# A change to a kernel

A Trainium2 kernel in raw Bass. Each change is traced through the code before it is run; then its result is given, and at the end why.

## The inputs

From the reference program:

~~~python
D_MODEL = 2048
BATCH = 1
SEQ = 512
DEPTH = 1
HEAD_DIM = 128
MIX_W = D_MODEL
RET_HEADS = (MIX_W // 2) // HEAD_DIM
RET_W = RET_HEADS * HEAD_DIM
RET_CHUNK = 128
DSA_HEADS = (MIX_W // 2) // HEAD_DIM
DSA_KV_HEADS = 2
DSA_W = DSA_HEADS * HEAD_DIM
DSA_KV_W = DSA_KV_HEADS * HEAD_DIM
IDX_HEADS = 16
IDX_DIM = 64
TOPK_MAX = 256
Q_BLOCK = 128
D_FF = 4 * D_MODEL
N_MOD = 6
IN_SPLITS = (RET_W, RET_W, RET_W, RET_W,
             DSA_W, DSA_KV_W, DSA_KV_W,
             IDX_HEADS * IDX_DIM, IDX_DIM, IDX_HEADS)
IN_WIDTH = sum(IN_SPLITS)
EPS = 1e-6
kernel_name = "hybrid_retention_dsa_adaln_block"
_drawn_inputs = setup_inputs
def setup_inputs(seed: int = 0) -> dict:
    key = jax.random.key(seed)
    ks = jax.random.split(key, 16)
    nrm = jax.random.normal
    f32 = jnp.float32
    return {
        "x": nrm(ks[0], (BATCH, SEQ, D_MODEL), f32),
        "c": nrm(ks[1], (BATCH, D_MODEL), f32),
        "w_ada": nrm(ks[2], (DEPTH, D_MODEL, N_MOD * D_MODEL), f32) * (0.5 * D_MODEL ** -0.5),
        "b_ada": nrm(ks[3], (DEPTH, N_MOD * D_MODEL), f32) * 0.01,
        "norm1_g": 1.0 + 0.02 * nrm(ks[4], (DEPTH, D_MODEL), f32),
        "norm2_g": 1.0 + 0.02 * nrm(ks[5], (DEPTH, D_MODEL), f32),
        "w_in": nrm(ks[6], (DEPTH, D_MODEL, IN_WIDTH), f32) * (D_MODEL ** -0.5),
        "ret_beta": 1.0 + 0.02 * nrm(ks[7], (DEPTH, RET_W), f32),
        "q_norm_g": 1.0 + 0.02 * nrm(ks[8], (DEPTH, HEAD_DIM), f32),
        "k_norm_g": 1.0 + 0.02 * nrm(ks[9], (DEPTH, HEAD_DIM), f32),
        "idx_k_norm_g": 1.0 + 0.02 * nrm(ks[10], (DEPTH, IDX_DIM), f32),
        "dsa_beta": 1.0 + 0.02 * nrm(ks[11], (DEPTH, DSA_W), f32),
        "w_out": nrm(ks[12], (DEPTH, MIX_W, D_MODEL), f32) * (MIX_W ** -0.5),
        "w_mlp1": nrm(ks[13], (DEPTH, D_MODEL, D_FF), f32) * (D_MODEL ** -0.5),
        "w_mlp2": nrm(ks[14], (DEPTH, D_FF, D_MODEL), f32) * (D_FF ** -0.5),
    }
def setup_inputs(seed=0):
    import zlib
    import numpy as np
    out = dict(_drawn_inputs(seed))
    spreads = {}
    factors = {'b_ada': 3.281,
     'norm1_g': 8.0,
     'norm2_g': 21.226,
     'ret_beta': 36.558,
     'q_norm_g': 8.0,
     'k_norm_g': 8.0,
     'idx_k_norm_g': 8.0,
     'dsa_beta': 25.912}
    for name, (base, spread) in spreads.items():
        noise = np.random.default_rng([zlib.crc32(name.encode()), seed]).standard_normal(out[name].shape)
        drawn = base * np.exp(spread * noise) if base else spread * noise
        out[name] = __import__('jax').numpy.asarray(drawn.astype(out[name].dtype))
    for name, factor in factors.items():
        out[name] = (out[name] * factor).astype(out[name].dtype)
    return out
~~~

## The kernel

This version passes the check below. Parts that the changes do not touch are left out, as marked.

~~~python
import math
import numpy as np
import concourse.bass as bass
from concourse import mybir
F32 = mybir.dt.float32
F32R = mybir.dt.float32r
ALU = mybir.AluOpType
ACT = mybir.ActivationFunctionType
P = 128
L = 512
D = 2048
NB = L // P
KT = D // P
FF = 4 * D
# ... lines 15 to 29 left out
HI, LO = 0, 1
PASSES = ((HI, HI), (HI, LO), (LO, HI))
# ... lines 32 to 39 left out
Q_SMALL, Q_IQ = 4 * U_SMALL, 4 * U_IQ
U_WO = U_LOOP + KV * PER_G
U_MLP = U_WO + 8
PER_C = 8
STEPS = FF // 1024
GR_DQ, GR_RG, GR_RQ, GR_RK, GR_RV = range(5)
Q_LOOP, Q_WO, Q_MLP = 4 * U_LOOP, 4 * U_WO, 4 * U_MLP
# ... lines 47 to 64 left out
def need(eng, sem, value):
    if isinstance(value, int) and value <= 0:
# ... lines 67 to 70 left out
        self.eng, self.sem, self.n = eng, sem, 0
# ... lines 72 to 79 left out
def build(nc, x, vecs, b_ada, consts, w_ada, w_in, w_out, w_mlp1, w_mlp2, out):
# ... lines 81 to 84 left out
    raw = at("raw", 65536, [P, 2, 4096])
    w_hi = at("w_hi", 98304, [P, 4, 1024], F32R)
    w_lo = at("w_lo", 114688, [P, 4, 1024], F32R)
    XR = 131072
    resid = at("resid", XR, [P, KT, L])
# ... lines 90 to 103 left out
    mod = small("mod", 6 * KT)
# ... lines 105 to 115 left out
    RC = RB + 4352 + 2048
# ... lines 117 to 150 left out
    mid = at("mid", RC, [P, 8, 2, L], F32R)
    relu = at("relu", RC + 32768, [P, 2, L])
    out_nat = at("out_nat", RC + 32768, [P, 2, L])
    sq = at("sq", RC + 36864, [P, 2, L])
    pj = nc.alloc_psum_tensor("pj", [P, 4, L], F32)
    pa = nc.alloc_psum_tensor("pa", [P, 4, L], F32)
# ... lines 157 to 160 left out
    sem = nc.alloc_semaphore
    const_landed, rows_landed = sem("const_landed"), sem("rows_landed")
    x_landed = [sem("x_landed0"), sem("x_landed1")]
    first_landed = [sem(f"first_landed{i}") for i in range(4)]
    ada_landed = [sem("ada_landed0"), sem("ada_landed1"), sem("ada_landed2")]
    raw_landed = [sem("raw_landed0"), sem("raw_landed1")]
    xT_stored, resid_landed = sem("xT_stored"), sem("resid_landed")
    ret_stored = [sem("ret_stored0"), sem("ret_stored1")]
    v_taken, nat_stored = sem("v_taken"), sem("nat_stored")
    ret_landed = [sem(f"ret_landed{i}") for i in range(3)]
    out_stored = [sem("out_stored0"), sem("out_stored1")]
    hi_done, lo_done, chunk_used = sem("hi_done"), sem("lo_done"), sem("chunk_used")
    proj_done, proj_free = sem("proj_done"), sem("proj_free")
    rows_turned, rows_taken = sem("rows_turned"), sem("rows_taken")
    half_set, silu_exp, silu_ready = sem("half_set"), sem("silu_exp"), sem("silu_ready")
    x_turned, x_taken = sem("x_turned"), sem("x_taken")
    x_squared = sem("x_squared")
    diag_ready, rstd_spread = sem("diag_ready"), sem("rstd_spread")
    ms_ready, rstd_ready = sem("ms_ready"), sem("rstd_ready")
    c_wide_ready = sem("c_wide_ready")
    first_used, first_taken = sem("first_used"), sem("first_taken")
    ada_added = sem("ada_added")
    mod_summed, mod_taken = sem("mod_summed"), sem("mod_taken")
# ... lines 184 to 199 left out
    added = sem("added")
    ss_ready, ss_summed = sem("ss_ready"), sem("ss_summed")
    t2_ready, h2_hi, h2_ready = sem("t2_ready"), sem("h2_hi"), sem("h2_ready")
    relu_done, sq_ready, mid_hi, mid_ready = sem("relu_done"), sem("sq_ready"), sem("mid_hi"), sem("mid_ready")
# ... lines 204 to 207 left out
    w1_v = w_mlp1.rearrange("(k p) n -> p k n", p=P)
    w2_v = w_mlp2.rearrange("(k p) n -> p k n", p=P)
    ada_v = w_ada.rearrange("(k p) n -> p k n", p=P)
    def unit_source(u):
# ... lines 212 to 217 left out
        elif u < U_WO:
            g, m = divmod(u - U_LOOP, PER_G)
            first_col = {GR_DQ: COL_DQ, GR_RG: COL_RG, GR_RQ: COL_RQ, GR_RK: COL_RK, GR_RV: COL_RV}[m // 2]
            k, col = 8 * (m % 2), first_col + 512 * g
        else:
            half_, v = divmod(u - U_WO, 4)
# ... lines 224 to 227 left out
    def raw_chunk(u, j):
        slot = raw[:, u % 2, :]
        if u <= U_SMALL:
            width = 4 * LATE if u == U_SMALL else EARLY
            return slot[:, width * j:width * j + width]
        if is_tiles(u):
            return slot.rearrange("p (k n) -> p k n", k=8)[:, :, P * j:P * j + P]
        return slot[:, 1024 * j:1024 * j + 1024]
    def split_chunk(w, u, j):
        if u <= U_SMALL:
            return w[:, j, 0:4 * LATE if u == U_SMALL else EARLY]
        if is_tiles(u):
            return w[:, j, :].rearrange("p (k n) -> p k n", k=8)
        return w[:, j, :]
# ... lines 242 to 266 left out
    ADA_AFTER, after = {}, 0
    for n in range(2, ADA_PIECES):
        after = max(after, ada_place(n)[2] - 1)
        ADA_AFTER.setdefault(after, []).append(n)
    block = nc.Block()
    with block:
        @block.sync
        def _(sp):
            def ada_piece(n):
                (sec, k), (b, _, freed) = divmod(n, 4), ada_place(n)
                if n == 0:
                    sp.wait_ge(first_used, 32)
                if n == ADA_EARLY[0]:
                    sp.wait_ge(xT_stored, 16)
                    sp.wait_ge(t_ready, KT)
                if n == ADA_LATE[0]:
                    sp.wait_ge(idx_done, len(ITEMS))
                need(sp, ada_added, freed)
                col = 2 * D + 512 * sec
                sp.dma_start(ada_rows[b][:], ada_v[:, 4 * k:4 * k + 4, col:col + 512]).then_inc(ada_landed[b], 16)
            def store(g, gr, tb):
                use = 8 * g + 4 * (gr - GR_RQ) + tb
                sp.wait_ge(stage_ready, use + 1)
                sp.dma_start(ret_dram[gr - 1, P * tb:P * tb + P, 512 * g:512 * g + 512],
                             stage[:, use % 2, :]).then_inc(ret_stored[use % 2], 16)
            def store_nat(kind, g, taken, count):
                sp.wait_ge(taken, count)
                sp.dma_start(ret_dram[kind, :, 512 * g:512 * g + 512].rearrange("(b p) n -> p b n", p=P),
                             nat[:]).then_inc(nat_stored, 16)
            def load_head(k):
                g = k // 4
                if k < 3:
                    sp.wait_ge(y_ready, HEADS)
                    sp.wait_ge(mod_taken, 8 + ADA_SUMS)
                else:
                    sp.wait_ge(z_ready, k - 2)
                for s in range(2):
                    sp.wait_ge(ret_stored[s], 64 * (g + 1))
                sp.wait_ge(nat_stored, 32 * (g + 1))
                for kind in range(4):
                    sp.dma_start(ret[:, k % 3, kind], ret_dram[kind, :, P * k:P * k + P]
                                 .rearrange("(b p) d -> p b d", p=P)).then_inc(ret_landed[k % 3], 16)
            def slot(q):
                if Q_LOOP <= q < Q_WO:
                    g, r = divmod(q - Q_LOOP, PER_GQ)
# ... lines 312 to 321 left out
            def after_unit(u):
                if u == U_WO - 1:
                    for k in range(3):
                        load_head(k)
                    sp.wait_ge(yd_ready, HEADS)
                    sp.wait_ge(xT_stored, 16)
                    sp.dma_start(resid[:], xT_dram).then_inc(resid_landed, 16)
                for k in {U_WO: (3,), U_WO + 1: (4, 5), U_WO + 2: (6, 7)}.get(u, ()):
                    load_head(k)
            def load_unit(u):
                need(sp, lo_done, 4 * (u - 1))
                rows, width = (4, EARLY) if u < U_SMALL else (KT, LATE) if u == U_SMALL else (8, 512)
                dst = raw[:, u % 2, 0:rows * width].rearrange("p (k n) -> p k n", k=rows)
                sp.dma_start(dst, unit_source(u)).then_inc(raw_landed[u % 2], 16)
            def first_piece(cc, t):
                sec, s = divmod(t, 4)
                need(sp, first_used, 8 * cc + t - 3)
                col = D * (1 - sec) + 512 * cc
                sp.dma_start(first[t % 4][:].rearrange("p (k n) -> p k n", k=4),
                             ada_v[:, 4 * s:4 * s + 4, col:col + 512]).then_inc(first_landed[t % 4], 16)
            sp.dma_start(con[:], consts).then_inc(const_landed, 16)
            for s in range(2):
                sp.dma_start(x_nat[:, s, :], x[P * s:P * s + P, :]).then_inc(x_landed[s], 16)
            for t in range(4):
                first_piece(0, t)
            for s in range(2):
                sp.wait_ge(x_turned, 4 * s + 4)
                sp.wait_ge(x_squared, s + 1)
                sp.dma_start(x_nat[:, s, :], x[P * (s + 2):P * (s + 3), :]).then_inc(x_landed[s], 16)
# ... lines 351 to 353 left out
            for cc in range(1, 4):
                for t in range(8):
                    if t == 4:
                        if cc == 1:
                            sp.wait_ge(x_turned, 16)
                            sp.wait_ge(x_squared, 4)
                        load_unit(cc)
                    first_piece(cc, t)
            load_unit(U_SMALL)
            ada_piece(0)
            sp.wait_ge(x_taken, 16)
            sp.dma_start(xT_dram, resid[:]).then_inc(xT_stored, 16)
            ada_piece(1)
            for u in range(U_IQ, U_MLP):
                load_unit(u)
                for q in range(4 * (u - 2), 4 * (u - 1)):
                    slot(q)
                after_unit(u - 2)
            with sp.Fori(0, STEPS) as c:
                for m in range(PER_C):
                    u = U_MLP + m
                    sp.wait_ge(lo_done, 4 * (u - 1) + 4 * PER_C * c)
                    if m < 4:
                        a, hf = divmod(m, 2)
                        src = w1_v[:, 8 * hf:8 * hf + 8, bass.ds(1024 * c + 512 * a, 512)]
                    else:
                        src = w2_v[:, bass.ds(8 * c, 8), 512 * (m - 4):512 * (m - 3)]
                    sp.dma_start(raw[:, u % 2, :].rearrange("p (k n) -> p k n", k=8),
                                 src).then_inc(raw_landed[u % 2], 16)
        @block.scalar
        def _(act):
            def split_hi(u, j, trip=0):
                need(act, chunk_used, 4 * (u - 1) + j + 1 + 4 * PER_C * trip)
                if j == 0:
                    act.wait_ge(raw_landed[u % 2], 16 * (u // 2 + 1) + 16 * (PER_C // 2) * trip)
                act.activation(split_chunk(w_hi, u, j), raw_chunk(u, j), ACT.Copy).then_inc(hi_done, 1)
            def take_first(cc, sec):
                act.wait_ge(first_used, 8 * cc + 4 * sec + 4)
                need(act, mod_summed, cc)
                act.activation((shift_part if sec else part_rows)[:], pa[:, 3, :], ACT.Copy).then_inc(first_taken, 1)
            def h_high(kt):
                act.wait_ge(t_ready, kt + 1)
                act.activation(h[:, kt, HI, :], tmp1[:, kt % 2, :], ACT.Identity,
                               bias=mod[:, kt:kt + 1]).then_inc(h_hi, 1)
# ... lines 398 to 410 left out
            def take_iq(tile, place, bank, q):
                act.wait_ge(chunk_used, q + 1)
# ... lines 413 to 416 left out
            def take_group(g, group, done):
                for tb in range(NB):
                    if tb < 3:
                        act.wait_ge(proj_done, 3 * (1 + group + 5 * g) + tb + 1)
                    else:
                        act.wait_ge(chunk_used, Q_LOOP + PER_GQ * g + 8 * group + 8)
# ... lines 423 to 429 left out
                    act.activation(nat[:, tb, :], pj[:, tb, :], ACT.Copy).then_inc(done, 1)
# ... lines 431 to 444 left out
            def before_split(q):
                if Q_LOOP <= q < Q_WO:
                    g, r = divmod(q - Q_LOOP, PER_GQ)
# ... lines 448 to 461 left out
            def slot(q):
# ... lines 463 to 467 left out
                if Q_IQ + 4 <= q < Q_LOOP:
                    j = q - Q_IQ - 4
                    take_iq(IQ_ORDER[4 + j], 4 + j, pj[:, j, :], q)
                for n in items_at(q + 1):
                    index_relu(n)
                if Q_LOOP <= q < Q_WO:
                    g, r = divmod(q - Q_LOOP, PER_GQ)
# ... lines 475 to 482 left out
                if q == Q_WO - 3:
                    act.wait_ge(chunk_used, Q_WO - 4)
                    act.wait_ge(y_ready, HEADS)
                    for t in range(HEADS):
                        act.activation(h[:, t, HI, :], y_raw[:, t, :], ACT.Copy).then_inc(yd_hi, 1)
# ... lines 488 to 499 left out
            def retention_hi(k):
                act.wait_ge(z_turned, k + 1)
                act.activation(h[:, 8 + k, HI, :], pa[:, 0, :], ACT.Copy,
# ... lines 503 to 505 left out
            for tb in range(NB):
# ... lines 507 to 515 left out
                for q in range(4):
                    act.wait_ge(x_turned, 4 * tb + q + 1)
                    act.activation(resid[:, 4 * q:4 * q + 4, P * tb:P * tb + P],
                                   pj[:, q, :].rearrange("p (k t) -> p k t", k=4), ACT.Copy).then_inc(x_taken, 1)
# ... lines 520 to 536 left out
            for j in range(4):
                split_hi(U_MLP, j)
            for kt in range(KT):
                act.wait_ge(t2_ready, kt + 1)
                act.activation(h[:, kt, HI, :], relu[:, kt % 2, :], ACT.Identity,
                               bias=mod[:, 48 + kt:49 + kt]).then_inc(h2_hi, 1)
            def relu_tile(n, c):
                a, j = divmod(n, 4)
                act.wait_ge(chunk_used, 4 * (U_MLP + 2 * a + 1) + j + 1 + 32 * c)
                if isinstance(c, int) and c == 0 and n < 2:
                    act.wait_ge(h2_ready, KT)
                else:
                    act.wait_ge(sq_ready, 8 * c + n - 1)
                act.activation(relu[:, n % 2, :], (pa if a else pj)[:, j, :], ACT.Relu).then_inc(relu_done, 1)
            def mid_high(n, c):
                act.wait_ge(sq_ready, 8 * c + n + 1)
                act.activation(mid[:, n, HI, :], sq[:, n % 2, :], ACT.Copy).then_inc(mid_hi, 1)
            def output(t):
                act.wait_ge(out_turned, t + 1)
                need(act, out_stored[t % 2], 16 * (t // 2))
                act.activation(out_nat[:, t % 2, :], (pa if t // 4 % 2 else pj)[:, t % 4, :],
# ... lines 558 to 561 left out
            def mlp_step(c, from_chunk, last=False):
                for qn in range(from_chunk, 32):
                    split_hi(U_MLP + qn // 4, qn % 4, c)
                    if 8 <= qn < 12 or 16 <= qn < 20:
                        n = qn - 8 if qn < 12 else qn - 12
                        relu_tile(n, c)
                        if n > 0:
                            mid_high(n - 1, c)
                        if n == 7:
                            mid_high(n, c)
                    if last and qn > 20:
                        output(qn - 21)
                if last:
                    for t in range(11, KT):
                        output(t)
            mlp_step(0, 4)
            with act.Fori(1, STEPS - 1) as c:
                mlp_step(c, 0)
            mlp_step(STEPS - 1, 0, last=True)
            for s in range(2):
# ... lines 582 to 589 stand in the diff
            def root(dst, src, width):
                powers[0] += 1
                pool.wait_ge(ms_ready, powers[0])
                pool.tensor_tensor(dst, src, half[:, 0:1].to_broadcast([P, width]), ALU.pow).then_inc(rstd_ready, 1)
            def slot(q):
                if q == Q_SMALL:
                    root(ms[:, 0:8], ms[:, 0:8], 8)
                if q == Q_IQ:
# ... lines 598 to 605 left out
            root(ms[:, 0:NB], ms[:, 0:NB], NB)
            for q in range(Q_SMALL):
                split_lo(q // 4, q % 4)
            for q in range(Q_SMALL, Q_MLP):
                split_lo(q // 4, q % 4)
                slot(q - 4)
            for j in range(4):
                split_lo(U_MLP, j)
# ... lines 614 to 622 stand in the diff
            dve.memset(half[:], -0.5).then_inc(half_set, 1)
            own.step(dve.memset(c_wide[:], 0.0))
            dve.wait_ge(rows_turned, 1)
            dve.tensor_copy(bias_cols[:], pa[:, 0, 0:96]).then_inc(rows_taken, 1)
            dve.wait_ge(rows_turned, 2)
            dve.tensor_copy(vec[:, 0:V_ROWS], pa[:, 1, 0:V_ROWS]).then_inc(rows_taken, 1)
            dve.wait_ge(rows_taken, 2)
            own.step(dve.tensor_scalar(q_gain[:, 0:1], vec[:, V_QG:V_QG + 1], float(P) ** -0.5, None, ALU.mult))
            dve.wait_ge(silu_exp, 1)
            own.link(dve.tensor_scalar(csilu[:, 1, :], csilu[:, 1, :], 1.0, None, ALU.add))
            own.link(dve.reciprocal(csilu[:, 1, :], csilu[:, 1, :]))
            dve.tensor_tensor(csilu[:, 0, :], csilu[:, 1, :], vec[:, V_C:V_C + KT], ALU.mult).then_inc(silu_ready, 1)
# ... lines 635 to 637 left out
            def take_mod(n):
                col = 2 * KT + 4 * n
                dve.wait_ge(mod_summed, 4 + n + 1)
                dve.tensor_tensor(mod[:, col:col + 4], pa[:, 3, 0:4], bias_cols[:, col:col + 4],
                                  ALU.add).then_inc(mod_taken, 1)
            def take_first_mods(cc):
                dve.wait_ge(mod_summed, cc + 1)
                for sec in range(2):
                    col = KT * (1 - sec) + 4 * cc
                    dve.tensor_tensor(mod[:, col:col + 4], pa[:, 3, 4 * sec:4 * sec + 4], bias_cols[:, col:col + 4],
                                      ALU.add).then_inc(mod_taken, 1)
            def spread(stat, diag, ready_count):
                dve.wait_ge(rstd_ready, ready_count)
                for tb in range(NB):
                    dve.tensor_scalar(diag[:, tb, :], ident, stat[:, tb:tb + 1], None, ALU.mult).then_inc(diag_ready, 1)
            def fold(kt0, which, scale_col, norm_row, count):
                own.link(dve.scalar_tensor_tensor(gain[:, which, kt0:kt0 + count],
                                                  mod[:, scale_col + kt0:scale_col + kt0 + count], 1.0,
                                                  vec[:, norm_row + kt0:norm_row + kt0 + count], ALU.add, ALU.mult))
            def modulate(kt, which, src, rstd, tmp, shift_col, ready, hi_sem, done, go):
                if go == 0:
                    need(dve, done, kt - 1)
                    dve.scalar_tensor_tensor(tmp[:, kt % 2, :], src[:, kt, :], gain[:, which, kt:kt + 1], rstd,
                                             ALU.mult, ALU.mult).then_inc(ready, 1)
                else:
                    dve.wait_ge(hi_sem, kt + 1)
                    dve.scalar_tensor_tensor(h[:, kt, LO, :], tmp[:, kt % 2, :], mod[:, shift_col + kt:shift_col + kt + 1],
                                             h[:, kt, HI, :].bitcast(F32), ALU.add, ALU.subtract).then_inc(done, 1)
            for cc in range(4):
                if cc == 0:
                    dve.wait_ge(x_squared, NB)
                    dve.tensor_scalar(ms[:, 0:NB], ms[:, 0:NB], 1.0 / D, EPS, ALU.mult, ALU.add).then_inc(ms_ready, 1)
# ... lines 670 to 676 left out
                for m in range(5):
                    kt = 4 * cc + m
                    if m < 4:
                        modulate(kt, 0, resid, rstd1[:], tmp1, 0, t_ready, h_hi, h_ready, 0)
                    if m > 0:
                        modulate(kt - 1, 0, resid, rstd1[:], tmp1, 0, t_ready, h_hi, h_ready, 1)
            def bank_ready(u_last, ni, b):
                if b < 3:
                    dve.wait_ge(proj_done, 3 * ni + b + 1)
                else:
                    dve.wait_ge(chunk_used, 4 * u_last + 4)
            def mean_square(src, n, width):
                places = L // width
                for i in range(n):
# ... lines 691 to 693 left out
                    own.step(dve.tensor_tensor_reduce(junk[:, at_:at_ + width], src(i), src(i), 1.0, 0.0, ALU.mult, ALU.add,
                                                      ms[:, i:i + 1]))
                own.wait()
                dve.tensor_scalar(ms[:, 0:n], ms[:, 0:n], 1.0 / width, EPS, ALU.mult, ALU.add).then_inc(ms_ready, 1)
            def take_small():
                for tb in range(NB):
                    dve.wait_ge(chunk_used, 4 * U_SMALL + 4)
                    own.step(dve.tensor_copy(ik_nat[:, tb, :], pj[:, tb, 0:IDX_DIM]))
                    dve.tensor_scalar(w_idx[:, tb, :], pj[:, tb, IDX_DIM:SMALL], (IDX_HEADS * IDX_DIM) ** -0.5, None,
                                      ALU.mult).then_inc(proj_free, 1)
# ... lines 704 to 706 left out
            def scale_small():
                dve.wait_ge(rstd_ready, 3)
                for tb in range(NB):
                    for twice in range(2):
                        dve.tensor_scalar(ik2[:, tb, twice, :], ik_nat[:, tb, :], ms[:, tb:tb + 1], None,
                                          ALU.mult).then_inc(ik_ready, 1)
            def take_kv():
                dve.wait_ge(xT_stored, 16)
                for tb in range(NB):
                    bank_ready(U_SMALL - 1, 0, tb)
                    own.step(dve.tensor_copy(k_nat[:, tb, :], pj[:, tb, 0:KV * P]))
                    dve.tensor_copy(v_nat[:, tb, :], pj[:, tb, KV * P:]).then_inc(proj_free, 1)
                own.wait()
                mean_square(lambda i: k_nat[:, i // 2, P * (i % 2):P * (i % 2) + P], 8, P)
            def scale_k():
                dve.wait_ge(rstd_ready, 2)
                for i in range(8):
                    k_i = k_nat[:, i // 2, P * (i % 2):P * (i % 2) + P]
                    dve.tensor_scalar(k_i, k_i, ms[:, i:i + 1], None, ALU.mult).then_inc(k_ready, 1)
            def take_kT():
                for g in range(KV):
                    dve.wait_ge(k_turned, g + 1)
                    dve.tensor_scalar(kT[:, g, :], pa[:, 1 + g, :], vec[:, V_KG:V_KG + 1], None,
                                      ALU.mult).then_inc(kT_ready, 1)
            def take_ikT():
                dve.wait_ge(ik_turned, 1)
                dve.tensor_scalar(ikT[:], pa[:, 0, :], vec[:, V_IG:V_IG + 1], None, ALU.mult).then_inc(ikT_ready, 1)
            def index_item(n):
                i, hh = ITEMS[n]
                dst = score[:, SCORE_AT[i]:SCORE_AT[i] + span(i)]
                src, w_col = stage[:, n % 2, 0:span(i)], w_idx[:, i, hh:hh + 1]
                dve.wait_ge(idx_taken, n + 1)
                if hh == 0:
                    dve.tensor_scalar(dst, src, w_col, None, ALU.mult).then_inc(idx_added, 1)
                else:
                    dve.wait_ge(idx_added, n)
                    dve.scalar_tensor_tensor(dst, src, w_col, dst, ALU.mult, ALU.add).then_inc(idx_added, 1)
            def topk_round(n):
                i, k = 1 + n // (TOPK // 8), n % (TOPK // 8)
                s_i = score[:, SCORE_AT[i]:SCORE_AT[i] + span(i)]
                if k == 0:
                    dve.wait_ge(idx_added, 24 + 8 * i)
                    own.link(dve.tensor_tensor(s_i[:, span(i) - P:], s_i[:, span(i) - P:], neg, ALU.add))
                own.link(dve.max(m8[:], s_i))
                own.link(dve.match_replace(s_i, m8[:], s_i, TAKEN))
                if k == TOPK // 8 - 1:
                    own.link(dve.tensor_scalar(masks[:, MASK_AT[i]:MASK_AT[i] + span(i)], s_i, 0.5 * (TAKEN + DROP),
                                               DROP, ALU.is_gt, ALU.mult))
            def mean_q(g):
                dve.wait_ge(q_squared, 16 * g + 16)
                dve.tensor_scalar(ms[:], ms[:], 1.0 / P, EPS, ALU.mult, ALU.add).then_inc(ms_ready, 1)
            def take_rotated(g, gr):
                dec = C_QDEC if gr == GR_RQ else C_KDEC
                for tb in range(NB):
                    use = 8 * g + 4 * (gr - GR_RQ) + tb
                    x3 = pj[:, tb, :].rearrange("p (h d two) -> p h d two", h=4, two=2)
# ... lines 763 to 769 left out
                    own.step(dve.tensor_tensor(s3[:, :, :, 0], x3[:, :, :, 0], cos, ALU.mult))
                    own.step(dve.tensor_tensor(s3[:, :, :, 1], x3[:, :, :, 0], sin, ALU.mult))
                    own.step(dve.tensor_tensor(r0, x3[:, :, :, 1], sin, ALU.mult))
                    dve.tensor_tensor(r1, x3[:, :, :, 1], cos, ALU.mult).then_inc(proj_free, 1)
                    own.wait()
                    own.step(dve.tensor_tensor(s3[:, :, :, 0], s3[:, :, :, 0], r0, ALU.subtract))
                    dve.wait_ge(proj_free, 8 + 16 * g + 4 * gr + tb + 1)
                    own.link(dve.tensor_tensor(s3[:, :, :, 1], s3[:, :, :, 1], r1, ALU.add))
                    sh = stage[:, use % 2, :].rearrange("p (h d) -> p h d", h=4)
                    d_ = con[:, dec + 8 * tb + 4 * g:dec + 8 * tb + 4 * g + 4].unsqueeze(2).to_broadcast([P, 4, P])
                    dve.tensor_tensor(sh, sh, d_, ALU.mult).then_inc(stage_ready, 1)
            def masked_logits(hd):
                for i in (0, 2, 1, 3):
                    bank, col = LOGIT_AT[i]
                    dve.wait_ge(logits_done, 3 * hd + bank + 1)
                    own.step(dve.tensor_tensor_reduce(
                        prob[:, MASK_AT[i]:MASK_AT[i] + span(i)], pa[:, bank, col:col + span(i)],
                        masks[:, MASK_AT[i]:MASK_AT[i] + span(i)], 1.0, -3.0e38, ALU.add, ALU.max, mx[:, i:i + 1]))
                own.wait()
                g, j = divmod(hd, PER_KV)
                dve.wait_ge(rstd_ready, 4 + g)
                dve.scalar_tensor_tensor(mx[:, 4:8], mx[:, 0:4], -1.0, q_rstd(j), ALU.mult,
                                         ALU.mult).then_inc(logits_ready, 1)
            def normalise(hd):
                dve.wait_ge(exp_done, 4 * hd + 4)
                own.link(dve.reciprocal(sums[:, 4:8], sums[:, 0:4]))
                for i in range(NB):
                    p_i = prob[:, MASK_AT[i]:MASK_AT[i] + span(i)]
                    dve.tensor_scalar(p_i, p_i, sums[:, 4 + i:5 + i], None, ALU.mult).then_inc(p_ready, 1)
            def take_y(hd):
                dve.wait_ge(pv_done, hd + 1)
                dve.tensor_scalar(y_raw[:, hd, :], pa[:, 3, :], vec[:, V_DB + hd:V_DB + hd + 1], None,
                                  ALU.mult).then_inc(y_ready, 1)
            def ada_add(n):
# ... lines 804 to 809 left out
                for i in range(4):
                    c_col = csilu[:, 0, 4 * (n % 4) + i:4 * (n % 4) + i + 1]
                    if n % 4 == 0 and i == 0:
                        last = dve.tensor_scalar(acc[:], ada_rows[b][:, i, :], c_col, None, ALU.mult)
                    else:
                        last = dve.scalar_tensor_tensor(acc[:], ada_rows[b][:, i, :], c_col, acc[:], ALU.mult, ALU.add)
# ... lines 816 to 819 left out
            for q in range(Q_WO):
# ... lines 821 to 836 left out
                if q >= Q_LOOP:
                    g, r = divmod(q - Q_LOOP, PER_GQ)
# ... lines 839 to 859 left out
            for t in range(HEADS):
                dve.wait_ge(yd_hi, t + 1)
                dve.tensor_tensor(h[:, t, LO, :], y_raw[:, t, :], h[:, t, HI, :].bitcast(F32),
                                  ALU.subtract).then_inc(yd_ready, 1)
            def add_out(v, last):
                t = v % KT
                dve.wait_ge(chunk_used, 4 * U_WO + v + 1)
                if v == 0:
                    dve.wait_ge(resid_landed, 16)
                if last:
                    dve.wait_ge(added, v - KT + 1)
                dve.scalar_tensor_tensor(resid[:, t, :], pj[:, t % 4, :], mod[:, 2 * KT + t:2 * KT + t + 1],
                                         resid[:, t, :], ALU.mult, ALU.add).then_inc(added, 1)
                if last:
                    dve.wait_ge(added, v + 1)
                    if t == 0:
                        own.link(dve.tensor_tensor(ss[:], resid[:, t, :], resid[:, t, :], ALU.mult))
                    elif t < KT - 1:
                        own.link(dve.tensor_tensor(sq[:, 0, :], resid[:, t, :], resid[:, t, :], ALU.mult))
                        if t < KT - 2:
                            own.link(dve.tensor_tensor(ss[:], ss[:], sq[:, 0, :], ALU.add))
                        else:
                            dve.tensor_tensor(ss[:], ss[:], sq[:, 0, :], ALU.add).then_inc(ss_ready, 1)
                    else:
                        dve.tensor_tensor(sq[:, 1, :], resid[:, t, :], resid[:, t, :], ALU.mult).then_inc(ss_ready, 1)
# ... lines 885 to 887 left out
            def ret_inner(k):
                dve.wait_ge(inner_done, k + 1)
                dve.tensor_tensor(innerT[:].rearrange("p (n c) -> p n c", n=NB),
                                  pa[:, 3, :].rearrange("p (n c) -> p n c", n=NB),
                                  causal.unsqueeze(1).to_broadcast([P, NB, P]), ALU.mult).then_inc(inner_ready, 1)
            def ret_norm(k):
# ... lines 894 to 900 left out
                dve.tensor_scalar(ms[:, 0:NB], bn2[:, :, 1], EPS, None, ALU.add).then_inc(ms_ready, 1)
                dve.wait_ge(rstd_ready, 6 + k)
                for n in range(NB):
                    own.step(dve.tensor_scalar(z[:, n, :], pa[:, 3, P * n:P * n + P], bn2[:, n, 0:1], ms[:, n:n + 1],
                                               ALU.subtract, ALU.mult))
                own.wait()
                dve.tensor_tensor(z[:], z[:], gate_e[k % 2][:].rearrange("p (b d) -> p b d", b=NB),
                                  ALU.mult).then_inc(z_ready, 1)
            def silu_gate(k):
                e = gate_e[k % 2][:]
                dve.wait_ge(rg_exp, k + 1)
                own.link(dve.tensor_scalar(e, e, 1.0, None, ALU.add))
                own.link(dve.reciprocal(e, e))
                own.link(dve.tensor_tensor(e, e, ret[:, k % 3, 0].rearrange("p b d -> p (b d)"), ALU.mult))
            def ret_low(k):
                dve.wait_ge(yr_hi, k + 1)
                dve.scalar_tensor_tensor(h[:, 8 + k, LO, :], pa[:, 0, :], vec[:, V_RB + k:V_RB + k + 1],
                                         h[:, 8 + k, HI, :].bitcast(F32), ALU.mult, ALU.subtract).then_inc(yr_ready, 1)
            silu_gate(0)
            for r in range(16):
                add_out(r, False)
                k, odd = divmod(r, 2)
# ... lines 923 to 934 left out
            for r in range(16, 32):
                add_out(r, True)
            dve.wait_ge(ss_summed, 1)
            dve.tensor_scalar(ms[:, 0:NB], pa[:, 2, 0:NB], 1.0 / D, EPS, ALU.mult, ALU.add).then_inc(ms_ready, 1)
            spread(ms, diag2, 14)
            dve.wait_ge(rstd_spread, 2)
            for kt in range(KT + 1):
                if kt < KT:
# ... lines 943 to 970 stand in the diff
                for n, (a, b) in enumerate(PASSES):
                    last = pe.matmul(dst, lhs[a], rhs[b], start=start and n == 0, stop=stop and n == 2)
                return last
            def turn(dst, src):
                return pe.transpose(dst, src, ident)
            def tokens_chunk(u, j, k0, is_first, is_last, freed, count, items=()):
                pe.wait_ge(lo_done, 4 * u + j + 1)
                for tb in range(NB):
                    if is_first and j == 0 and freed is not None:
                        pe.wait_ge(freed, count + tb + 1)
                    for kk in range(2):
                        kt = k0 + 2 * j + kk
                        cols = slice(512 * kk, 512 * kk + 512)
                        last = product(pj[:, tb, :], [h[:, kt, s, P * tb:P * tb + P] for s in (HI, LO)],
                                       [w_hi[:, j, cols], w_lo[:, j, cols]],
                                       is_first and j == 0 and kk == 0, is_last and j == 3 and kk == 1)
                    if is_last and j == 3 and tb < 3:
                        last.then_inc(proj_done, 1)
                    if tb == NB - 1:
                        last.then_inc(chunk_used, 1)
                    if tb % 2 == 0:
                        for n in items[tb:tb + 2]:
                            index_item(n)
            def features_chunk(q, src, k0, bank, start, stop, ready=None, count=0, trip=0, items=(), last_head=None):
                j = q % 4
                pe.wait_ge(lo_done, q + 1 + 32 * trip)
                for kk in range(8):
                    if ready is not None:
                        pe.wait_ge(ready, count + kk + 1)
                    last = product(bank, [w[:, j, P * kk:P * kk + P] for w in (w_hi, w_lo)],
                                   [src[:, k0 + kk, s, :] for s in (HI, LO)], start and kk == 0, stop and kk == 7)
                    if kk == 7:
                        last.then_inc(chunk_used, 1)
                    if last_head is not None and kk == 5:
                        ret_back(last_head)
                    if kk in (1, 3, 6):
# ... lines 1007 to 1010 left out
            def turn_x(tb):
                pe.wait_ge(x_landed[tb % 2], 16 * (tb // 2 + 1))
                for q in range(4):
                    need(pe, x_taken, 4 * tb + q - 3)
                    for m in range(4):
                        last = turn(pj[:, q, P * m:P * m + P], x_nat[:, tb % 2, P * (4 * q + m):P * (4 * q + m + 1)])
# ... lines 1017 to 1026 left out
            def silu_rows(src, s, start, stop):
                for i in range(4):
                    last = pe.matmul(pa[32 * i:32 * i + 32, 3, :], c_wide[:, 4 * s + i, :], src[i], start=start, stop=stop)
                return last
            def first_rows(cc, t):
                sec, s = divmod(t, 4)
# ... lines 1033 to 1048 left out
            def early_chunk(kt):
                j = kt % 4
                pe.wait_ge(h_ready, kt + 1)
                pe.wait_ge(lo_done, kt + 1)
                for tb in range(NB):
                    last = product(pj[:, tb, :], [h[:, kt, s, P * tb:P * tb + P] for s in (HI, LO)],
                                   [w_hi[:, j, 0:512], w_lo[:, j, 0:512]], kt == 0, kt == KT - 1)
                    if kt == KT - 1 and tb < 3:
                        last.then_inc(proj_done, 1)
                for t in range(IQ_EARLY):
                    cols = slice(512 + P * t, 512 + P * t + P)
                    last = product(pa[:, t, :], [w_hi[:, j, cols], w_lo[:, j, cols]],
                                   [h[:, kt, s, :] for s in (HI, LO)], kt == 0, kt == KT - 1)
                last.then_inc(chunk_used, 1)
# ... lines 1063 to 1086 left out
            for j in range(4):
                pe.wait_ge(lo_done, Q_SMALL + j + 1)
                if j == 0:
                    pe.wait_ge(mod_taken, 8)
                for kk in range(4):
                    cols = slice(LATE * kk, LATE * kk + P)
                    product(pa[:, 3, :], [w_hi[:, j, cols], w_lo[:, j, cols]],
                            [h[:, 4 * j + kk, s, :] for s in (HI, LO)], j == 0 and kk == 0, j == 3 and kk == 3)
                for tb in range(NB):
                    if j == 0:
                        pe.wait_ge(proj_free, tb + 1)
                    for kk in range(4):
                        cols = slice(LATE * kk + P, LATE * kk + LATE)
                        last = product(pj[:, tb, 0:SMALL],
                                       [h[:, 4 * j + kk, s, P * tb:P * tb + P] for s in (HI, LO)],
                                       [w_hi[:, j, cols], w_lo[:, j, cols]],
                                       j == 0 and kk == 0, j == 3 and kk == 3)
                last.then_inc(chunk_used, 1)
# ... lines 1105 to 1137 left out
            for q in range(Q_IQ, Q_LOOP):
                hf, j = divmod(q - Q_IQ, 4)
                if hf == 0:
                    pe.wait_ge(proj_free, 4 + j + 1)
                features_chunk(q, h, 8 * hf, pj[:, j, :], hf == 0, hf == 1, items=items_at(q))
# ... lines 1143 to 1157 left out
            def head_logits(hd):
                g, j = divmod(hd, PER_KV)
# ... lines 1160 to 1187 left out
            for q in range(Q_LOOP, Q_WO):
                g, r = divmod(q - Q_LOOP, PER_GQ)
                group, hf = r // 8, r % 8 // 4
# ... lines 1191 to 1194 left out
                tokens_chunk(q // 4, q % 4, 8 * hf, hf == 0, hf == 1, freed, count, items_at(q))
# ... lines 1196 to 1242 left out
            for r in range(32):
                half_, t = divmod(r, KT)
                if r >= 4:
                    pe.wait_ge(added, r - 3)
                if r < 4:
                    pe.wait_ge(v_taken, 4 + r + 1)
                features_chunk(4 * U_WO + r, h, 8 * half_, pj[:, t % 4, :], True, True,
                               (yd_ready if half_ == 0 else yr_ready) if t == 0 else None,
                               last_head=HEADS - 1 if r == KT else None)
                if r < 16:
                    k, odd = divmod(r, 2)
# ... lines 1254 to 1264 left out
            for part in range(2):
                pe.wait_ge(ss_ready, part + 1)
                for tb in range(NB):
                    cols = slice(P * tb, P * tb + P)
                    last = pe.matmul(pa[:, 2, tb:tb + 1], sq[:, 1, cols] if part else ss[:, cols], ones[:, 0:1],
# ... lines 1270 to 1272 left out
            def output(t):
                pe.wait_ge(added, 32 + KT * (STEPS - 1) + t + 1)
                for tb in range(NB):
                    last = turn((pa if t // 4 % 2 else pj)[:, t % 4, P * tb:P * tb + P], resid[:, t, P * tb:P * tb + P])
                last.then_inc(out_turned, 1)
            def first_unit():
                for kks, banks in (((0, 1, 2, 3), ()), ((4, 5, 6, 7), range(4))):
                    order = [(j, kk) for j in banks for kk in kks] if banks else [(j, kk) for kk in kks for j in range(4)]
                    for j, kk in order:
                        if kk == 0:
                            pe.wait_ge(lo_done, 4 * U_MLP + j + 1)
                        if j == 0:
                            pe.wait_ge(h2_ready, kk + 1)
                        last = product(pj[:, j, :], [w[:, j, P * kk:P * kk + P] for w in (w_hi, w_lo)],
                                       [h[:, kk, s, :] for s in (HI, LO)], kk == 0, False)
                        if kk == 7:
                            last.then_inc(chunk_used, 1)
            def mlp_step(c, final=False, first=False):
                if first:
                    first_unit()
                for m in range(1 if first else 0, 4):
                    a, hf = divmod(m, 2)
                    banks = pa if a else pj
                    for j in range(4):
                        if hf == 0:
                            pe.wait_ge(added, (24 if a == 0 else 28) + j + 1 + 16 * c)
                        features_chunk(4 * (U_MLP + m) + j, h, 8 * hf, banks[:, j, :], hf == 0, hf == 1,
                                       h2_ready if a == 0 and j == 0 else None, 8 * hf, c)
                for v in range(4):
                    banks = pa if v % 2 else pj
                    for j in range(4):
                        if v < 2:
                            pe.wait_ge(relu_done, 4 * v + j + 1 + 8 * c)
                        elif final:
                            pe.wait_ge(out_ready, 4 * (v - 2) + j + 1)
                        else:
                            pe.wait_ge(added, 32 + 4 * (v - 2) + j + 1 + 16 * c)
                        q = 4 * (U_MLP + 4 + v) + j
                        pe.wait_ge(lo_done, q + 1 + 32 * c)
                        for kk in range(8):
                            if v == 0 and j == 0:
                                pe.wait_ge(mid_ready, kk + 1 + 8 * c)
                            last = product(banks[:, j, :], [w[:, j, P * kk:P * kk + P] for w in (w_hi, w_lo)],
                                           [mid[:, kk, s, :] for s in (HI, LO)], kk == 0, kk == 7)
                        last.then_inc(chunk_used, 1)
                        if final and 4 * v + j > 0:
                            output(4 * v + j - 1)
                if final:
                    output(KT - 1)
            mlp_step(0, first=True)
            with pe.Fori(1, STEPS - 1) as c:
                mlp_step(c)
            mlp_step(STEPS - 1, final=True)
# ... lines 1326 to 1366 left out
~~~

## The check

Each version is built for the chip and then run in the instruction-level simulator with its race detector on. The run must end, and the outputs must be finite and agree with the reference within bounds. A version can fail by a data race, a semaphore race, a deadlock, NaN or inf, wrong values, a read of memory that it has not written, or a refusal by the build. The simulator fills memory that was never written with NaN and refuses most reads of bytes that still belong to an earlier tile. The race detector takes semaphore waits and drains, with what follows from them, as order. Queue order serves between TensorE's matmuls and transposes, except in the row-tile case below; on another engine it does not order a compute instruction's write after an earlier compute instruction's read, whatever the distance. It also counts as data races, when nothing orders them, two engines on one PSUM bank and 32-partition quadrant, reads included; two matmuls from different row tiles of one tiling mode into one bank and quadrant; and two Pool instructions in which different Q7 cores both read or both write the same 16 partitions, the cores being counted from each operand's start partition. A wait on an engine's compute instruction covers its earlier compute instructions. Most reads of SBUF or PSUM bytes last written under another tensor's name are refused, padding included.

## Change 1, to the kernel above

~~~diff
--- before.py
+++ after.py
@@ -582,8 +582,8 @@
                 act.wait_ge(out_stored[s], 16 * KT // 2)
         @block.gpsimd
         def _(pool):
-            def split_lo(u, j, trip=0):
-                pool.wait_ge(hi_done, 4 * u + j + 1 + 4 * PER_C * trip)
+            def split_lo(u, j):
+                pool.wait_ge(hi_done, 4 * u + j + 1)
                 pool.tensor_tensor(split_chunk(w_lo, u, j), raw_chunk(u, j), split_chunk(w_hi, u, j).bitcast(F32),
                                    ALU.subtract).then_inc(lo_done, 1)
             powers = [0]
@@ -614,9 +614,6 @@
             root(ms[:, 0:NB], ms[:, 0:NB], NB)
             for j in range(4, 32):
                 split_lo(U_MLP + j // 4, j % 4)
-            with pool.Fori(1, STEPS) as c:
-                for j in range(32):
-                    split_lo(U_MLP + j // 4, j % 4, c)
         @block.vector
         def _(dve):
             own = Steps(dve, dve_step)
@@ -943,28 +940,46 @@
                     modulate(kt, 1, resid, pa[:, 2, :], relu, 3 * KT, t2_ready, h2_hi, h2_ready, 0)
                 if kt > 0:
                     modulate(kt - 1, 1, resid, pa[:, 2, :], relu, 3 * KT, t2_ready, h2_hi, h2_ready, 1)
-            def mlp_step(c, last):
-                for n in range(9):
-                    if n < 8:
-                        dve.wait_ge(relu_done, 8 * c + n + 1)
-                        if n > 1:
-                            dve.wait_ge(mid_ready, 8 * c + n - 1)
-                        dve.tensor_tensor(sq[:, n % 2, :], relu[:, n % 2, :], relu[:, n % 2, :],
-                                          ALU.mult).then_inc(sq_ready, 1)
-                    if n > 0:
-                        dve.wait_ge(mid_hi, 8 * c + n)
-                        dve.tensor_tensor(mid[:, n - 1, LO, :], sq[:, (n - 1) % 2, :],
-                                          mid[:, n - 1, HI, :].bitcast(F32), ALU.subtract).then_inc(mid_ready, 1)
-                dve.wait_ge(mid_ready, 8 * c + 8)
-                dve.wait_ge(added, 32 + 16 * c)
-                for t in range(KT):
-                    v, j = divmod(t, 4)
-                    dve.wait_ge(chunk_used, 4 * (U_MLP + 4 + v) + j + 1 + 32 * c)
-                    dve.scalar_tensor_tensor(resid[:, t, :], (pa if v % 2 else pj)[:, j, :],
-                                             mod[:, 5 * KT + t:5 * KT + t + 1], resid[:, t, :], ALU.mult,
-                                             ALU.add).then_inc(added, 1)
-            with dve.Fori(0, STEPS) as c:
-                mlp_step(c, False)
+            def split_lo(u, j, trip):
+                dve.wait_ge(hi_done, 4 * u + j + 1 + 4 * PER_C * trip)
+                dve.tensor_tensor(split_chunk(w_lo, u, j), raw_chunk(u, j), split_chunk(w_hi, u, j).bitcast(F32),
+                                  ALU.subtract).then_inc(lo_done, 1)
+            def square_mid(n, c):
+                dve.wait_ge(relu_done, 8 * c + n + 1)
+                if n > 1:
+                    dve.wait_ge(mid_ready, 8 * c + n - 1)
+                dve.tensor_tensor(sq[:, n % 2, :], relu[:, n % 2, :], relu[:, n % 2, :], ALU.mult).then_inc(sq_ready, 1)
+            def mid_low(n, c):
+                dve.wait_ge(mid_hi, 8 * c + n + 1)
+                dve.tensor_tensor(mid[:, n, LO, :], sq[:, n % 2, :], mid[:, n, HI, :].bitcast(F32),
+                                  ALU.subtract).then_inc(mid_ready, 1)
+            def add_tile(t, c):
+                v, j = divmod(t, 4)
+                dve.wait_ge(chunk_used, 4 * (U_MLP + 4 + v) + j + 1 + 32 * c)
+                dve.wait_ge(added, 32 + 16 * c + t)
+                dve.scalar_tensor_tensor(resid[:, t, :], (pa if v % 2 else pj)[:, j, :],
+                                         mod[:, 5 * KT + t:5 * KT + t + 1], resid[:, t, :], ALU.mult,
+                                         ALU.add).then_inc(added, 1)
+            def mlp_step(c, splits):
+                for qn in range(32):
+                    if splits:
+                        split_lo(U_MLP + qn // 4, qn % 4, c)
+                        if qn < 4:
+                            add_tile(12 + qn, c - 1)
+                    if 8 <= qn < 12 or 16 <= qn < 20:
+                        n = qn - 8 if qn < 12 else qn - 12
+                        square_mid(n, c)
+                        if n > 0:
+                            mid_low(n - 1, c)
+                        if n == 7:
+                            mid_low(n, c)
+                    if qn >= 20:
+                        add_tile(qn - 20, c)
+            mlp_step(0, False)
+            with dve.Fori(1, STEPS) as c:
+                mlp_step(c, True)
+            for t in range(12, KT):
+                add_tile(t, STEPS - 1)
         @block.tensor
         def _(pe):
             def product(dst, lhs, rhs, start, stop):
~~~

### Trace

1. The diff in order.
 - Hunk 1: Pool's `split_lo` loses `trip`; its wait becomes `hi_done >= 4*u + j + 1`. It touches `w_lo`, `raw`, `w_hi`, `lo_done`.
 - Hunk 2: Pool's `Fori(1, STEPS)` of 32 splits per trip goes. Pool still does the splits of trip 0 of the MLP.
 - Hunk 3: the DVE's `mlp_step(c, last)` is replaced by `split_lo` (trips 1 to 7), `square_mid`, `mid_low`, `add_tile`, interleaved over `qn` in 0..31. Tiles 12 to 15 of trip c are added in trip c+1 at `qn < 4`, or after the loop. It touches `sq`, `relu`, `mid`, `resid`, `pj`, `pa`, `w_lo`, `raw`, `w_hi`, `mod`, and increments the semaphores `lo_done`, `sq_ready`, `mid_ready`, `added`.

 Below, B = 4*U_MLP, and counts are given relative to B.

2. Operands of the new DVE split. It is a `tensor_tensor` with SBUF inputs `raw_chunk` and `split_chunk(w_hi)`, output `w_lo`, all starting at partition 0. VectorE reads and writes SBUF, and one start quadrant serves both inputs. It is legal. The names and the expression match Pool's form.

3. Values of `hi_done` and `lo_done`. Pool's trip 0 splits bring `lo_done` to B+32. DVE trip 1, qn=0 waits `hi_done >= B+33` and makes the next increment. Trip 7, qn=31 waits B+32+224 = B+256, and 8 trips of 32 give B+256. The totals agree with the waits of PE (`q + 1 + 32*c`) and SP (`4*(u-1) + 32*c`).

4. `lo_done` now has two producers. Question: is Pool's last increment of trip 0 ordered before the DVE's first increment of trip 1?
 - The DVE before trip 1: the last operation of `mlp_step(0, False)` is `add_tile(11, 0)`, with v=2, j=3. It waits `chunk_used >= 4*(U_MLP+6)+4` = B+28. PE's chunk 28 had waited `lo_done >= B+28`. Pool's splits up to the 28th are therefore ordered.
 - DVE trip 1, qn=0 waits `hi_done >= B+33`. ScalarE's `split_hi(U_MLP, 0, 1)` needs `chunk_used >= 4*(U_MLP-1)+1+32` = B+29. PE's 29th chunk waited `lo_done >= B+29`. That covers Pool's 29th split.
 - ScalarE also waits `raw_landed[0]` for the trip 1 load. SP issues that load after `lo_done >= 4*(U_MLP-1)+32` = B+28, which adds nothing.
 - Pool's 30th, 31st and 32nd splits (unit U_MLP+7, chunks 1, 2, 3) wait on `hi_done` B+30 to B+32. ScalarE's printed waits in this stretch are on `chunk_used`, `raw_landed`, `sq_ready`; none is on those `lo_done` values.
 Nothing printed places them before the DVE's first split.

5. Consequence for the waiters. PE waits `lo_done >= B+30` before chunk (U_MLP+7, 1). With Pool at 29, the count reaches 30 either through Pool's 30th split or through the DVE's trip 1 split. In the second case PE would read `w_lo[:, 1, :]` before Pool has written unit 7's low part there. Could another PE wait close this? For v=3, j=1 PE also waits `added >= 32+4+1+1` = 38, made by `add_tile(5, 0)` long before. It does not order Pool's 30th split. PE's wait can be met by different increments.

6. SP has the same ambiguity. In trip 1, m=1 it waits `lo_done >= 4*U_MLP + 32` = B+32 before reloading `raw` slot (U_MLP+1)%2, which Pool's 32nd split reads. Can the DVE get ahead of Pool by more than one? Its second split needs `hi_done` B+34, then `chunk_used` B+30, hence PE's wait for B+30, which the DVE's first increment may have met. Either engine's increment can supply the last count.

7. The usual timing favours Pool: ScalarE makes `hi_done` B+30 once `chunk_used` is B+26, several chunks before B+29. That is speed only. The detector counts waits and what follows from them, so distance closes nothing.

8. Inside later trips the DVE is the only producer of `lo_done`. Trip 4, qn=0 follows qn=31 of trip 3 in the same stream, and the DVE finishes the increments of these compute instructions in order. The defect sits only at the hand-over.

9. Overwrite of `w_lo` by the DVE. Trip c, chunk j writes `w_lo[:, j, :]` after `hi_done`, which follows `chunk_used` of the previous unit's chunk j. PE's read is over, given that `lo_done` means what it says.

10. Removed waits: `dve.wait_ge(mid_ready, 8*c+8)` and `added >= 32+16*c`. `square_mid(0, c)` and `square_mid(1, c)` have no `mid_ready` wait, yet overwrite `sq` read by `mid_low(6)` and `mid_low(7)`. In between, `add_tile(0)` waits chunk U_MLP+4, j=0, for which PE waited `mid_ready` up to 8+8*c; that orders both. Each `add_tile` waits `added >= 32+16*c+t`, so `resid` updates run one after another.

11. Deadlock. PE unit 0 of trip 1 waits `added >= 25+j+16` = 41+j, made by tiles 8 to 11 in trip 0 at qn 28 to 31. Unit 2 waits 45+j, made by tiles 12 to 15 at qn 0 to 3 of trip 1. At qn >= 20 both the split and `add_tile(qn-20)` need `chunk_used` qn-3. In the final trip PE's `output(0)` follows chunk index 17 and needs tile 0 at qn=20, which needs chunk count 17 only. ScalarE's `output(0)` comes after `split_hi` 21. No cycle appears.

12. PSUM banks. Tiles 12 to 15 read `pa` while PE's unit 0 writes `pj`; unit 2 writes `pa[:, j]` only after `added` 45+j. Tiles 0 to 3 free `pj` for v=2 through `added >= 33+j`. No shared bank is left unordered.

13. Weighing. The values, deadlock and bank checks close. What remains is `lo_done` at the change from Pool to the DVE: Pool's increments 30 to 32 and the DVE's first are unordered, and PE's wait for B+30 can be met by either. The possible data race on `w_lo` follows from this, and the semaphore race exists on every schedule. The forecast is a semaphore race on `lo_done` at the start of MLP trip 1.

Verdict before the run: it fails with a semaphore race (chance of passing: 6 in 100).

### Result

The version failed with a semaphore race.

~~~text
SemaphoreRace: DVE (I-4478) increments semaphore 125:lo_done from 172 to 173 and is not ordered after PE (I-10489)'s wait for it >= 170, which can be met by Pool (I-2375) (incremented it to 170) and also by this update: on hardware the wait may pass after either.
~~~

## Trying a fix

Steps 4 and 5 found this fault. With B = 140, PE's wait for `lo_done >= 170` is B+30, and the DVE's 172 to 173 is its first trip 1 split. The DVE must wait for Pool's total, 4 * U_MLP + 32 = 172, before its loop.

~~~diff
--- before.py
+++ after.py
@@ -977,4 +977,5 @@
                         add_tile(qn - 20, c)
             mlp_step(0, False)
+            dve.wait_ge(lo_done, 4 * U_MLP + 32)
             with dve.Fori(1, STEPS) as c:
                 mlp_step(c, True)
~~~

Only Pool can supply 172, so every DVE increment of `lo_done` now follows all the increments that the waits of PE and SP up to 172 count. Later counts come from the DVE alone. Deadlock is the new risk: Pool's last split needs `hi_done` B+32, hence `chunk_used` B+28, which the DVE has already waited for in `add_tile(11, 0)`. No cycle arises. A hidden second fault remains possible, though the other handshakes recount cleanly. Chance of passing: 91 in 100.

The patched version passed the check.

The pass confirms that waiting for Pool's total before the DVE loop removes the reported race and brings no deadlock or hidden fault under the check; it was not run on a chip. It cures the fault and keeps the DVE's splits. It gives up the overlap of Pool's last three splits with the DVE's first. The same wait covers PE's waits for B+31 and B+32 and SP's for B+32, so no printed place is left to mend.

## Why change 1 failed

The rule comes from the message: a wait that can be met by either of two increments races when the later one is ordered neither after the wait nor after the increments that the wait counted. In the kernel before the change Pool alone incremented `lo_done`, in the order of its splits, so each count named one split.

A chip could be harmed too (not run): the engines are unsynchronized except through semaphores, so if Pool lags, PE reads `w_lo[:, 1, :]` before unit U_MLP+7's low part is there.

The trace in hindsight. The forecast was right, and by the real cause. Steps 4 and 5 decided it and hold but for one detail. That detail in step 4 is false: with 4*U_MLP = 140, U_MLP is 35, so ScalarE's `split_hi(U_MLP, 0, 1)` waits on `raw_landed[1]`, not `raw_landed[0]`. The load behind it is still issued after `lo_done` B+28, so the argument stands. The result bears out step 7: Pool was in fact ahead in the run, and the check objected all the same. The pass also bears out steps 10 to 12 on removed waits, deadlock and banks for the simulator.

To carry over. When part of a loop's work moves to another engine but keeps the same counting semaphore, check each wait for a count that the old engine should supply: the new engine's first increment must be ordered after the increments which that wait counts, or after the wait itself. If neither holds, the wait can be met by the wrong engine.
